# Modulated attention block with two head types, gated projection, layer norm

A Trainium2 kernel in Tile, and a series of changes to it. Each change is traced through the code, then its result is given.

The kernel normalises and modulates x, keeps it transposed as high and low parts in u_hi and u_lo, and forms queries, keys, gates and values for eight head pairs with three matmuls per product. A loop over 128 units (pair, head, query block) issues scores in scores_turn and takes up their weights in weights_turn, 2 turns later for pairs 0 and 1 and 5 turns later for the others, while generators fill in projection work between them. Pairs 0 to 3 weight keys by sigmoids and a running product, pairs 4 to 7 by a softmax with forget-gate rows read back from f_dr. Pairs 0 and 1 transpose weights on TensorE through the PSUM tile t_pair of tag "T"; later pairs transpose F16 parts by DMA, and from unit 34 on score tiles alternate between tags "S" and "T". Tile derives the waits from tile accesses and from slots per tag, with a few issue_after orders added.

## The inputs

The reference program's inputs, by name, type and shape:

~~~text
x: float32 [1, 1024, 1024]
c: float32 [1, 1024]
w_ada: float32 [1, 1024, 3072]
b_ada: float32 [1, 3072]
w_in: float32 [1, 1024, 4104]
b_f: float32 [1, 8]
w_out: float32 [1, 1024, 1024]
ln_g: float32 [1, 1024]
ln_b: float32 [1, 1024]
~~~

## The kernel

This version passes the check below. Parts that the changes do not touch are left out, as marked.

~~~python
from contextlib import ExitStack
import concourse.bass as bass
import concourse.tile as tile
from concourse import mybir
from concourse.masks import make_identity
from concourse._compat import with_exitstack
F32 = mybir.dt.float32
F32R = mybir.dt.float32r
F16 = mybir.dt.float16
BF16 = mybir.dt.bfloat16
AF = mybir.ActivationFunctionType
ALU = mybir.AluOpType
P = 128
SEQ = 1024
D = 1024
NB = 8
NPAIR = 8
HD = 64
EPS = 1e-5
ALPHA = 2.0 ** 0.25
SCALE = HD ** -0.5
MASKED = -1.0e30
BIG = 3.0e38
UP = 2.0 ** 15
FIRST_CROSSED = 2
# ... lines 26 to 43 left out
):
    nc = tc.nc
    cp = ctx.enter_context(tc.tile_pool(name="const", bufs=1))
    sb = ctx.enter_context(tc.tile_pool(name="sb", bufs=1))
    ps = ctx.enter_context(tc.tile_pool(name="ps", bufs=1, space=bass.MemoryType.PSUM))
    dr = ctx.enter_context(tc.tile_pool(name="dr", bufs=1, space=bass.MemoryType.DRAM))
    def big(tag, bufs, name, dt=F32, shape=None):
        return sb.tile(shape or [P, 1024], dt, tag=tag, bufs=bufs, name=name)
    def att_tile(name, dt=F32):
        return big("att", 6, name, dt)
    def pt_tile(name, dt=F32R, shape=None):
        return big("pt", 3, name, dt, shape or [P, 2, 1024])
    def acc_tile(name):
        return ps.tile([P, 512], F32, tag="acc", bufs=2, name=name)
    def pv_tile(name, which=0):
        return ps.tile([P, 512], F32, tag=f"pv{which}", bufs=1, name=name)
    t_pair, t_turn, s_turn = [], [0], [0]
    def t_tile(name):
        if not t_pair:
            t_pair.append(ps.tile([P, 2, 512], F32, tag="T", bufs=1, name="t_pair"))
        t_turn[0] += 1
        return t_pair[0][:, t_turn[0] % 2, :]
    def s_tile(name, one_of=1):
        s_turn[0] += one_of - 1
        return ps.tile([P, 2, 512], F32, tag="ST"[s_turn[0] % 2], bufs=1, name=name)
    RING = 5
    WARM = (4, 1, 1, 1, 1)
    NORM_ON = {6: nc.vector, 7: nc.vector}
    FGATE = 7
    FLOG = 8
    FROW = 16
    GATE = 20
    SPACE = 10
    BEHIND = 1
    NORM_SPACE = 3
    def after(*instructions):
        stack = ExitStack()
        for i in instructions:
            stack.enter_context(tc.issue_after(i.ins))
        return stack
    ident = cp.tile([P, P], F32, tag="ident", name="ident")
    make_identity(nc, ident)
    causal = cp.tile([P, P], F32, tag="causal", name="causal")
# ... lines 87 to 89 left out
    ones = cp.tile([P, 1], F32, tag="ones", name="ones")
    nc.gpsimd.memset(ones, 1.0)
    half = cp.tile([P, 1], F32R, tag="half", name="half")
    nc.gpsimd.memset(half.bitcast(F32), 0.5)
    qz = [[cp.tile([P, P], F32R, tag=f"qz{h}{b}", name=f"qz{h}{b}") for b in range(2)] for h in range(2)]
# ... lines 95 to 97 left out
    gate = cp.tile([P, D], F32, tag="gate", name="gate")
    mhalf = cp.tile([P, 1], F32, tag="mhalf", name="mhalf")
    nc.gpsimd.memset(mhalf, -0.5)
    y_dr = dr.tile([NPAIR, P, SEQ], F32, tag="y_dr", name="y_dr")
    wo_dr = dr.tile([2, NPAIR, P, D], F32, tag="wo_dr", name="wo_dr")
    f_dr = dr.tile([8, SEQ], F32, tag="f_dr", name="f_dr")
    def raw_tile(name):
        return sb.tile([P, 528], F32, tag="wraw", bufs=2, name=name)
    def ring_w(key):
        return [sb.tile([P, 528], F32R, tag=tag, bufs=RING, name=f"{tag}_{key}") for tag in ("whi", "wlo")]
    def fetch_w(key, src, n, scale=None, home=None):
        raw = raw_tile(f"raw_{key}")[:, :n]
        nc.sync.dma_start(raw, src)
# ... lines 111 to 116 left out
    def fetch_half(p, m, h):
        return fetch_w(f"{p}_{m}_{h}", w_qkg[p, m, h], 512)
    def fetch_m(p, m):
        return [fetch_half(p, m, h) for h in range(2)]
    E = mybir.EngineType
# ... lines 122 to 125 left out
    c_sb = cp.tile([P, NB], F32, tag="c_sb", name="c_sb")
    xt, wss_sb, late_x = [], [], []
    def load_x(t):
        if t == 6:
            late_x.append(pt_tile("x_67", F32))
        xi = att_tile(f"x_{t}") if t < 6 else late_x[0][:, t - 6, :]
        nc.sync.dma_start(xi, x[t * P:(t + 1) * P, :])
        xt.append(xi)
    def load_ss(kb):
        t = sb.tile([P, 2, D], F32, tag="v", bufs=3, name=f"wss_{kb}")
        step = 512 if kb == 1 else D
        for i in range(2):
            for a in range(0, D, step):
                nc.sync.dma_start(t[:, i, a:a + step], w_ss[kb, :, i, a:a + step])
        wss_sb.append(t)
    bss_sb = cp.tile([P, NB, 2], F32, tag="bss", name="bss_sb")
# ... lines 142 to 146 left out
    cm = cp.tile([P, NB], F32, tag="cm", name="cm")
    sc = cp.tile([P, NB], F32, tag="sc", name="sc")
# ... lines 149 to 151 left out
    def busy(n, acc, m=4):
        for _ in range(n):
            nc.tensor.matmul(acc.rearrange("p (a b) -> p a b", a=4)[:, :m, :], ident,
                             ident.rearrange("p (a b) -> p a b", a=1).to_broadcast([P, m, P]),
                             start=True, stop=True)
# ... lines 157 to 161 left out
    def ln_finish(st, name):
        mv = sb.tile([P, 2], F32, tag="mv", bufs=3, name=f"mv_{name}")
        aggr[0] = nc.vector.bn_aggr(mv, st)
        rs = sb.tile([P, 2], F32, tag="rs", bufs=3, name=f"rs_{name}")
        nc.gpsimd.tensor_scalar_add(rs[:, 0:1], mv[:, 1:2], EPS)
        powed[0] = nc.gpsimd.tensor_tensor(rs[:, 0:1], rs[:, 0:1], mhalf, op=ALU.pow)
        return mv, rs
    def ln_stats(src, name, behind):
        st = sb.tile([P, 3, 6], F32, tag="st", bufs=3, name=f"st_{name}")[:, :2, :]
        for h, first in enumerate(behind):
            with after(*first):
                nc.vector.bn_stats(st[:, h, :], src[:, h * 512:h * 512 + 512])
        return ln_finish(st, name)
    u_hi = [big(f"u{kb}", 1, f"uh_{kb}", F32R) for kb in range(NB)]
    u_lo = [big(f"v{kb}", 1, f"ul_{kb}", F32R) for kb in range(NB)]
    modc = cp.tile([P, NB, 2], F32, tag="modc", name="modc")
    norm = {}
    def norm_stats(t, *behind):
        mv, rs = norm[t] = ln_stats(xt[t], f"a{t}", behind or ((), ()))
        if t not in NORM_ON:
            nc.gpsimd.tensor_scalar(rs[:, 1:2], mv[:, 0:1], rs[:, 0:1], -1.0, op0=ALU.mult, op1=ALU.mult)
    def norm_x(t, a=0, b=D):
        mv, rs = norm[t]
        xs = xt[t][:, a:b]
        if t in NORM_ON:
            return NORM_ON[t].tensor_scalar(xs, xs, mv[:, 0:1], rs[:, 0:1], op0=ALU.subtract, op1=ALU.mult)
        return nc.scalar.activation(xs, xs, AF.Identity, scale=rs[:, 0:1], bias=rs[:, 1:2])
    turn_of = []
    def in_turn(make, *args):
        with after(*turn_of):
            turn_of[:] = [make(*args)]
        return turn_of[0]
    def mod_piece(kb, i, h):
        w = wss_sb[kb][:, i, h * 512:h * 512 + 512]
        so_far, then = ((t[:, kb, i:i + 1] for t in ((bss_sb, modc) if h == 0 else (modc, bss_sb))))
        return nc.vector.tensor_tensor_reduce(out=w, in0=sc_all[:, h, :], in1=w, op0=ALU.mult, op1=ALU.add, scale=1.0,
                                              scalar=so_far, accum_out=then)
    def mod_part(kb, i):
        w = wss_sb[kb][:, i, :].rearrange("p (a b) -> p a b", a=2)
        return nc.vector.tensor_tensor_reduce(out=w, in0=sc_all, in1=w, op0=ALU.mult, op1=ALU.add, scale=1.0,
                                              scalar=bss_sb[:, kb, i:i + 1], accum_out=modc[:, kb, i:i + 1])
    def mod_terms(kb, parts=(0, 1)):
        for i in parts:
            if kb == 1:
                for h in range(2):
                    in_turn(mod_piece, kb, i, h)
            else:
                in_turn(mod_part, kb, i)
    xT = {}
    def u_turn(kb, a=0, b=512, tp=None, tiles=None):
        tp = xT[kb, a] = tp or t_tile(f"xT_{kb}_{a}")
        for t in tiles or range(a // P, b // P):
            nc.tensor.transpose(tp[:, t * P - a:t * P - a + P], xt[t][:, kb * P:(kb + 1) * P], ident)
    def u_round(kb, a=0, b=512):
        full = xT[kb, a][:, :b - a]
        m = bss_sb if kb == 1 else modc
        nc.scalar.activation(u_hi[kb][:, a:b], full, AF.Identity, scale=m[:, kb, 0:1], bias=m[:, kb, 1:2])
        return nc.scalar.activation(full, full, AF.Identity, scale=m[:, kb, 0:1], bias=m[:, kb, 1:2])
    def u_split(kb):
        full = raw_tile(f"u_full_{kb}")[:, :512]
        psum = xT.pop((kb, 0))[:, :512]
        s, b = ((bss_sb if kb == 1 else modc)[:, kb, i:i + 1] for i in range(2))
        nc.scalar.activation(u_hi[kb][:, :512], psum, AF.Identity, scale=s, bias=b)
        last = nc.scalar.activation(full, psum, AF.Identity, scale=s, bias=b)
        nc.gpsimd.tensor_tensor(u_lo[kb][:, :512], full, u_hi[kb].bitcast(F32)[:, :512], op=ALU.subtract)
        return last
    def u_rest(kb, a=0, b=512):
        return nc.vector.tensor_tensor(u_lo[kb][:, a:b], xT.pop((kb, a))[:, :b - a],
                                       u_hi[kb].bitcast(F32)[:, a:b], op=ALU.subtract)
    def evac_q(p, ch, acc, qst, heads):
        s = slice(ch * 512, ch * 512 + 512)
        for h in heads:
# ... lines 234 to 236 left out
            nc.vector.scalar_tensor_tensor(qst[h][o, s], acc[r, :], SCALE, qst[h].bitcast(F32)[r, s],
                                           op0=ALU.mult, op1=ALU.subtract)
    def evac_k(p, ch, acc, kst, klo, heads):
        s = slice(ch * 512, ch * 512 + 512)
        for h in heads:
# ... lines 242 to 250 left out
    def evac_g(p, ch, acc, sg):
        s = slice(ch * 512, ch * 512 + 512)
        first = nc.scalar.activation(sg[:, s], acc, AF.Tanh, scale=0.5)
        nc.vector.scalar_tensor_tensor(sg[:, s], sg[:, s], 1.0, acc, op0=ALU.add, op1=ALU.mult)
        return first
    def m_step(acc, tiles, kt, ch):
        hi, lo = tiles[kt // 4]
        c = slice((kt % 4) * P, (kt % 4) * P + P)
        s = slice(ch * 512, ch * 512 + 512)
        nc.tensor.matmul(acc, hi[:, c], u_hi[kt][:, s], start=(kt == 0), stop=False)
        nc.tensor.matmul(acc, hi[:, c], u_lo[kt][:, s], start=False, stop=False)
        nc.tensor.matmul(acc, lo[:, c], u_hi[kt][:, s], start=False, stop=(kt == NB - 1))
    qst, kst, klo, sgt, vt = {}, {}, {}, {}, {}
    key_casts = []
    def make_q(p):
        qst[p] = [big("q", 4, f"q_{p}_{h}", F32R) for h in range(2)]
    def make_k(p):
        kst[p] = [big("k", 4, f"k_{p}_{h}", F32R) for h in range(2)]
        klo[p] = big("kl", 2, f"kl_{p}", F32R)
    def make_g(p):
        sgt[p] = big("sg", 2, f"sg_{p}")
    def evac_m(p, m, ch, acc, heads=(0, 1)):
        if m == 0:
            evac_q(p, ch, acc, qst[p], heads)
        elif m == 1:
            return evac_k(p, ch, acc, kst[p], klo[p], heads)
        else:
            return evac_g(p, ch, acc, sgt[p])
    def gen_m(p, m):
# ... lines 280 to 282 left out
        (make_q, make_k, make_g)[m](p)
        for ch in ((1, 0) if m == 2 and p >= 4 else (0, 1)):
            acc = acc_tile(f"m_{p}_{m}_{ch}")
            for kt in range(NB):
                m_step(acc, tiles, kt, ch)
# ... lines 288 to 290 left out
    fsb = cp.tile([P, 8, NB], F32, tag="fsb", name="fsb")
    flf = cp.tile([P, 1 + 8 * NB], F32, tag="flf", name="flf")
    nc.gpsimd.memset(flf[:, 0:1], 0.0)
    later = cp.tile([P, 8, NB], F32, tag="later", name="later")
    nc.gpsimd.memset(later, 1.0)
    nc.gpsimd.memset(later[:, :, 0:1], 0.0)
    v_evacs = []
    v_up, v_down, v_two = {}, {}, {}
    def gen_ranges():
        nc.gpsimd.tensor_copy(modc[:, 1, :], bss_sb[:, 1, :])
        m2 = rng[:, 0:2]
        nc.vector.tensor_reduce(out=m2, in_=modc.rearrange("p k i -> p i k"), op=ALU.max,
                                axis=mybir.AxisListType.X, apply_absolute_value=True)
        nc.vector.tensor_tensor(rng[:, 2:3], m2[:, 0:1], m2[:, 1:2], op=ALU.add)
        fr = modc.rearrange("p k i -> p (k i)")[:, :12]
        for g in range(1, 4):
            n = 528 if g == 1 else 512
            for h in range(4):
                raw = raw_tile(f"n{g}_{h}")[:, :n]
                nc.sync.dma_start(raw, w_vf[h] if g == 1 else w_v[g - 1, h])
                at = 4 * g - 4 + h
                nc.vector.tensor_tensor_reduce(out=raw, in0=raw, in1=raw, op0=ALU.mult, op1=ALU.add, scale=1.0,
                                               scalar=0.0, accum_out=fr[:, at:at + 1])
                for _ in range(NORM_SPACE):
                    yield
        row = t_tile("u_row")[0:1, :P]
        nc.tensor.transpose(row, rng[:, 2:3], ident)
        nc.vector.tensor_reduce(out=rng[0:1, 3:4], in_=row, op=ALU.max, axis=mybir.AxisListType.X)
        yield
        yield
        yield
        yield
        ps_r = t_tile("ranges")
        nc.tensor.matmul(ps_r[:, 0:1], ones[0:1, :].to_broadcast([1, P]), rng[0:1, 3:4], start=True, stop=True)
        nc.tensor.matmul(ps_r[:, 4:16], ones.to_broadcast([P, P]), fr, start=True, stop=True)
        top = rng[:, 4:5]
        nc.vector.tensor_scalar(top, ps_r[:, 0:1], 1.0e-30, None, op0=ALU.max)
        nc.vector.reciprocal(top, top)
        up, down = rng[:, 5:8], rng[:, 8:11]
        nc.vector.tensor_reduce(out=up, in_=ps_r[:, 4:16].rearrange("p (g h) -> p g h", h=4), op=ALU.add,
                                axis=mybir.AxisListType.X)
        nc.vector.tensor_scalar(up, up, 1.0e-30, None, op0=ALU.max)
        nc.gpsimd.tensor_tensor(up, up, mhalf.to_broadcast([P, 3]), op=ALU.pow)
        nc.gpsimd.tensor_scalar(up, up, top, 900.0, op0=ALU.mult, op1=ALU.mult)
        nc.vector.reciprocal(down, up)
        nc.vector.tensor_scalar(down, down, 1.0 / UP, None, op0=ALU.mult)
        for g in range(1, 4):
            v_up[g], v_down[g] = up[:, g - 1:g], down[:, g - 1:g]
    rng = bss_sb.rearrange("p k i -> p (k i)")
    def make_v(g):
        if 2 * g >= FIRST_CROSSED:
            v_two[g] = sb.tile([P, 2, NB, 256], F16, tag="v", bufs=3, name=f"v_g{g}")
            for i in range(2):
                vt[2 * g + i] = v_two[g][:, i]
            return
        for p in (2 * g, 2 * g + 1):
            vt[p] = sb.tile([P, NB, 256], F32R, tag="v", bufs=3, name=f"v_{p}")
    def v_tile(g, t, acc, quarters):
        n = 264 if g == 1 else 256
        ts_ = slice(t * P, (t + 1) * P)
        for kt in range(NB):
            hi, lo = quarters[kt // 2]
            s = slice((kt % 2) * n, (kt % 2) * n + n)
            nc.tensor.matmul(acc[:, :n], u_hi[kt][:, ts_], hi[:, s], start=(kt == 0), stop=False)
            nc.tensor.matmul(acc[:, :n], u_lo[kt][:, ts_], hi[:, s], start=False, stop=False)
            nc.tensor.matmul(acc[:, :n], u_hi[kt][:, ts_], lo[:, s], start=False, stop=(kt == NB - 1))
            if kt in (1, 3, 5):
                yield
        if g in v_two:
            v5 = v_two[g][:, :, t].rearrange("p i (x c) -> p i x c", c=HD)
            a5 = acc[:, :256].rearrange("p (i x c) -> p i x c", i=2, c=HD)
            up = v_up[g][:, 0:1]
            nc.scalar.activation(v5[:, :, 0::3, :], a5, AF.Copy, scale=up)
            for i in range(2):
                nc.vector.scalar_tensor_tensor(v5[:, i, 1:3, :], a5[:, i], up, v5[:, i, 0::3, :],
                                               op0=ALU.mult, op1=ALU.subtract)
        for i in range(0 if g in v_two else 2):
            v4 = vt[2 * g + i].rearrange("p t (x c) -> p t x c", c=HD)
            a4 = acc[:, i * P:(i + 1) * P].rearrange("p (x c) -> p x c", c=HD)
            v_evacs.append(nc.scalar.copy(v4[:, t, 0::3, :], a4))
            v_evacs.append(nc.vector.tensor_tensor(v4[:, t, 1:3, :], a4, v4.bitcast(F32)[:, t, 0::3, :],
                                                   op=ALU.subtract))
        if g == 1:
            nc.vector.tensor_tensor(fsb[:, :, t], acc[:, 256:264], bf_sb, op=ALU.add)
        yield
    def gen_v(g, quarters=None, tiles=range(NB)):
        n = 264 if g == 1 else 256
        if quarters is None:
            quarters = []
            for h in range(4):
                src = w_vf[h] if g == 1 else w_v[g - (g > 1), h]
                quarters.append(fetch_w(f"v{g}_{h}", src, 2 * n))
        yield
        yield
# ... lines 385 to 388 left out
    def gen_forget():
        ff = fsb.rearrange("p h t -> p (h t)")
        ab = cp.tile([P, 64], F32, tag="fab", name="fab")
        lf = flf[:, 1:]
        nc.vector.scalar_tensor_tensor(ab, ff, -1.0, ff, op0=ALU.mult, op1=ALU.max)
        for _ in range(FGATE):
            yield
# ... lines 396 to 402 left out
        with after(*lows[-1:]):
            nc.vector.scalar_tensor_tensor(lf, ff, 0.0, ab, op0=ALU.min, op1=ALU.add)
        pre = ff
        nc.vector.tensor_tensor_scan(pre, flf[:, 0:64], later.rearrange("p h t -> p (h t)"), initial=0.0,
                                     op0=ALU.add, op1=ALU.mult)
        for _ in range(FROW):
            yield
        scratch = att_tile("fscratch")
        tri, fr = scratch[:, :P], scratch[:64, P:2 * P]
        nc.gpsimd.memset(tri, 1.0)
        nc.gpsimd.affine_select(out=tri, in_=tri, pattern=[[1, P]], base=0,
                                channel_multiplier=-1, compare_op=ALU.is_ge, fill=0.0)
        f_ps = s_tile("f_ps", 2)
        fp = f_ps[:, 0, :64]
        nc.tensor.matmul(fp, tri, lf, start=True, stop=False)
        nc.tensor.matmul(fp, ones.to_broadcast([P, P]), pre, start=False, stop=True)
        fc = cp.tile([P, 64], F32, tag="fab", name="fc")
        nc.scalar.activation(fc, fp, AF.Copy, scale=-1.0)
        yield
        yield
        ft = f_ps[:64, 1, :P]
        nc.tensor.transpose(ft, fc, ident)
        nc.scalar.copy(fr, ft)
        nc.sync.dma_start(f_dr.rearrange("h (t p) -> (h t) p", p=P), fr)
        yield
    fb = {}
    def load_fb(hh):
        fb[hh] = att_tile(f"fb_{hh}")
        nc.scalar.dma_start(fb[hh], f_dr[hh:hh + 1, :].to_broadcast([P, SEQ]))
    st_w, st_pt = {}, {}
    zq = {}
    turn = [0, 0]
    def att_query(u):
        p, h, i = u
        zq[u] = z = qz[h][turn[h] % 2]
        turn[h] += 1
        r = slice(h * HD, h * HD + HD)
        nc.scalar.copy(z[r, :], qst[p][h].bitcast(F32)[r, i * P:i * P + P])
    homes, parts_at = {}, []
    HOMES = ((1, 12), (2, 0), (1, 0), (0, 0))
    LAST_HOMES = ((1, 12), (4, 8), (2, 0), (4, 0), (1, 0), (0, 0), (0, 0), (4, 0))
    def home(n):
        if n not in homes:
            homes[n] = (pt_tile(f"home_{n}", F16, [P, 2 * NB, 256]) if n < 3 else
                        sb.tile([P, 2 * NB, 256], F16, tag="v", bufs=3, name=f"home_{n}"))
        return homes[n]
    def place(taken, spaces, n):
        def last_use(c):
            return max((t for t, (m, a, b) in enumerate(taken) if m == c[0] and a < c[1] + n and c[1] < b), default=-1)
        m, a = min(((m, a) for m, lo, hi in spaces for a in range(lo, hi - n + 1)), key=last_use)
        taken.append((m, a, a + n))
        return home(m)[:, a:a + n, :]
    def two_parts(u):
        two = place(parts_at, ((3, 0, 16), (2, 8, 16)), u[2] + 1)
        return two.rearrange("p b (x c) -> p b x c", x=2)
    def cross(u, two):
        p, h, i = u
        j, qo = i // 2, (i % 2) * P
        if (p, h, j) not in st_pt:
            m, a = (LAST_HOMES if p == NPAIR - 1 else HOMES)[j if p < NPAIR - 1 else 2 * j + h]
            st_pt[p, h, j] = home(m)[:, a:a + 4 * j + 4, :]
        sent[:] = [nc.sync.dma_start(st_pt[p, h, j][:, :2 * i + 2, qo:qo + P],
                                     two.rearrange("p b x c -> p (b x c)"), transpose=True)]
    owed, sent, stores = [], [], []
    def pay(*last):
        while owed:
            owed.pop(0)(*last)
    def send(k):
        while stores and stores[0][0] < k:
            with after(*sent):
                nc.sync.dma_start(*stores.pop(0)[1:])
    masks, scaled, lows, gates = [], [], [], []
    def att_causal(u):
        p, h, i = u
        if p >= 4:
            if not masks:
                masks.append(pv_tile("causal_ps", 1)[:, :P])
                nc.vector.tensor_copy(masks[0], causal)
            f = fb[2 * (p - 4) + h]
            dg = slice(i * P, i * P + P)
            nc.vector.tensor_tensor(f[:, dg], f[:, dg], masks[0], op=ALU.add)
    def att_scores(u, following):
        p, h, i = u
        z = zq.pop(u)
        ke = (i + 1) * P
        ns = 1 if ke <= 512 else 2
        w = ke // ns
        qs = slice(i * P, i * P + P)
        if p >= 4:
            f = fb[2 * (p - 4) + h]
        S = s_tile(f"S_{p}_{h}_{i}", 1 if k_of[u] < 16 * FIRST_CROSSED + LAG else 2)
        halves = range(ns) if p >= 4 else range(ns)[::-1]
        for s in halves:
            ks = slice(s * w, s * w + w)
            nc.tensor.matmul(S[:, s, :w], qst[p][h][:, qs], kst[p][h][:, ks], start=True, stop=False)
            nc.tensor.matmul(S[:, s, :w], z, klo[p][:, ks], start=False, stop=True)
        v3 = lambda a: a[:, :ke].rearrange("p (a b) -> p a b", a=ns)
        if p >= 4:
            a = att_tile(f"a_{p}_{h}_{i}")
            nm = sb.tile([P, 1], F32, tag="nm", bufs=4, name=f"nm_{p}_{h}_{i}")
            l = sb.tile([P, 1], F32, tag="l", bufs=4, name=f"l_{p}_{h}_{i}")
            with after(*lows):
                reduced = nc.vector.tensor_tensor_reduce(out=v3(a), in0=S[:, :ns, :w], in1=v3(f),
                                               op0=ALU.add, op1=ALU.min, scale=-1.0, scalar=BIG,
                                               accum_out=nm)
            pay(reduced)
            if following:
                att_causal(following)
            nc.scalar.activation(a[:, :ke], a[:, :ke], AF.Exp, scale=-1.0, bias=nm, accum_out=l)
            nc.vector.reciprocal(l, l)
            nc.vector.tensor_scalar(l, l, UP, None, op0=ALU.mult)
            two = two_parts(u)
            hi, lo = two[:, :, 0, :], two[:, :, 1, :]
            ab = a[:, :ke].rearrange("p (b c) -> p b c", c=P)
            scaled[:] = [*scaled[-3:], nc.scalar.activation(hi, ab, AF.Copy, scale=l)]
            def rest(last):
                with after(last):
                    lows[:] = [nc.vector.scalar_tensor_tensor(lo, ab, l, hi, op0=ALU.mult, op1=ALU.subtract)]
                cross(u, two)
            owed.append(rest)
        else:
            kp = att_tile(f"kp_{p}_{h}_{i}")
            be = att_tile(f"be_{p}_{h}_{i}")
            with after(*key_casts):
                for s in halves:
                    nc.scalar.activation(kp[:, s * w:s * w + w], S[:, s, :w], AF.Sigmoid, scale=-1.0)
            key_casts.clear()
            last_act = nc.scalar.activation(v3(be), S[:, :ns, :w], AF.Sigmoid)
            gates[:] = [last_act]
            lo = ke - w
            rv = kp[:, lo:ke][:, ::-1]
            last_dve = nc.vector.tensor_tensor_scan(rv, rv, floor[:, :ke - lo], initial=0.0,
                                                    op0=ALU.mult, op1=ALU.max)
            if lo:
                rv = kp[:, :lo][:, ::-1]
                last_dve = nc.vector.tensor_tensor_scan(rv, rv, floor[:, P:P + 1].to_broadcast([P, lo]),
                                                        initial=kp[:, lo:lo + 1], op0=ALU.mult, op1=ALU.max)
            nc.gpsimd.tensor_tensor(be[:, :ke - 1], be[:, :ke - 1], kp[:, 1:ke], op=ALU.mult)
            nc.gpsimd.memset(be[:, ke - 1:ke], 0.0)
            if p < FIRST_CROSSED:
                st_w[u] = be
            else:
                bb = be[:, :ke].rearrange("p (b c) -> p b c", c=P)
                def rest(last, act=None):
                    two = two_parts(u)
                    hi, lo = two[:, :, 0, :], two[:, :, 1, :]
                    with after(*[act] if act else ()):
                        nc.scalar.activation(hi, bb, AF.Copy, scale=UP)
                    with after(last):
                        lows[:] = [nc.vector.scalar_tensor_tensor(lo, bb, UP, hi, op0=ALU.mult, op1=ALU.subtract)]
                    cross(u, two)
                pay(last_dve, last_act)
                owed.append(rest)
            return last_act, last_dve
    def att_transpose(u, between=()):
        p, h, i = u
        a = st_w.pop(u)
        j, qo = i // 2, (i % 2) * P
        for g in range((i // 4) + 1):
            n = min(4, i + 1 - 4 * g)
            if (p, h, j, g) not in st_pt:
                st_pt[p, h, j, g] = pt_tile(f"pt_{p}_{h}_{j}_{g}", F32R, [P, 2, 4, 256])
            hi, lo = (st_pt[p, h, j, g][:, x] for x in range(2))
            tp = t_tile(f"T_{p}_{h}_{i}_{g}")
            for b in range(n):
                kb = 4 * g + b
                nc.tensor.transpose(tp[:, b * P:(b + 1) * P], a[:, kb * P:(kb + 1) * P], ident)
            t3 = tp[:, :n * P].rearrange("p (a b) -> p a b", a=n)
            nc.scalar.copy(hi[:, :n, qo:qo + P], t3)
            lows[:] = [nc.vector.tensor_tensor(lo[:, :n, qo:qo + P], t3, hi.bitcast(F32)[:, :n, qo:qo + P],
                                               op=ALU.subtract)]
            while between:
                att_pv(*between.pop(0))
    y_last, summed, now = [], [], [0]
    def att_pv(p, h, j):
        acc = pv_tile(f"pv_{p}_{h}_{j}")
        last = 2 * j + 1
        if p >= FIRST_CROSSED:
            pt = st_pt[p, h, j]
            for kb in range(last + 1):
                q0 = P if kb == last else 0
                for x_ in range(2):
                    nc.tensor.matmul(acc[:, q0:256], vt[p][:, kb, h * P:(h + 1) * P], pt[:, 2 * kb + x_, q0:],
                                     start=(kb == 0 and x_ == 0), stop=(kb == last and x_ == 1))
            if p < 4:
                summed.append((acc, p, h, j))
            else:
                att_sum(acc, p, h, j)
            return
        acc2 = acc.rearrange("p (a b) -> p a b", a=2)
        for kb in range(last + 1):
            pt = st_pt[p, h, j, kb // 4][:, :, kb % 4]
            q0 = P if kb == last else 0
            nc.tensor.matmul(acc2[:, :, q0:], vt[p][:, kb, h * P:(h + 1) * P], pt[:, :, q0:],
                             start=(kb == 0), stop=(kb == last))
        if p < 4:
            summed.append((acc, p, h, j))
        else:
            att_sum(acc, p, h, j)
    def att_sum(acc, p, h, j):
# ... lines 603 to 605 left out
        ty = sb.tile([P, 512], F32, tag="ty", bufs=2, name=f"ty_{p}_{h}_{j}")
# ... lines 607 to 627 left out
    def chain(gens):
        for g in gens:
            yield from g
# ... lines 631 to 638 left out
    START = ((0, 0), (0, 1), (0, 2), (1, 0), (1, 1))
    NW = 4
# ... lines 641 to 644 left out
    def start_raw(n):
        if used[0] % 2 == 0:
            raws.append(big("qk"[len(raws) // 4], 4, f"raws_{len(raws)}"))
        a = used[0] % 2 * 512
        used[0] += n
        return raws[-1][:, a:a + n * 512]
    def load_w4(kb, n=1):
        raw = start_raw(n).rearrange("p (m c) -> p m c", m=NW)
        src = w_qkg.rearrange("p m h k c -> (p m) h k c")[0:NW, kb // 4, :, kb % 4 * P:(kb % 4 + n) * P]
        nc.sync.dma_start(raw, src.rearrange("m k c -> k m c"))
        for d in range(n):
            raw_w["k", kb + d] = raw[:, :, d * P:(d + 1) * P]
    def load_w1(h, raw=None):
        raw = start_raw(1) if raw is None else raw
        nc.sync.dma_start(raw, w_qkg[START[NW][0], START[NW][1], h])
        raw_w["h", h] = raw.rearrange("p (m c) -> p m c", m=4)
    def start_split(key):
        if key[0] == "h" or key[1] < 3:
            hi, lo = ring_w("st" + key[0] + str(key[1]))
# ... lines 664 to 672 left out
        split_at[key] = (in_turn(nc.vector.tensor_copy, h3, raw_w[key]) if key == ("k", 1)
                         else nc.scalar.copy(h3, raw_w[key]),
                         nc.gpsimd.tensor_tensor(l3, raw_w[key], h3.bitcast(F32), op=ALU.subtract))
    def start_steps(ns, accs, kb, a=0, b=512, parts=(0, 1), ends=None):
        first, last = ends or (kb == 0, kb == NB - 1)
        s = slice(a, b)
# ... lines 679 to 705 left out
    FIRST = 256
# ... lines 707 to 724 left out
    ALL = range(NW + 1)
    v0_w, v0_raw = {}, {}
    spare = big("sg", 2, "v0_w2", F32R)
    v0_home = {2: (spare[:, :512], spare[:, 512:]),
               3: [sb.tile([P, 512], F32R, tag="ty", bufs=2, name=f"v0_w3_{x}") for x in range(2)]}
    def v0_load(n):
        if n == 0:
            home = sb.tile([P, 4, 512], F32R, tag="v", bufs=3, name="v0_home")
            v0_home.update({m: (home[:, 2 * m], home[:, 2 * m + 1]) for m in range(2)})
        v0_raw[n] = start_raw(1)
        nc.sync.dma_start(v0_raw[n], w_v[0, n])
    def v0_split(n):
        hi, lo = v0_w[n] = v0_home[n]
        nc.scalar.copy(hi, v0_raw[n])
        nc.gpsimd.tensor_tensor(lo, v0_raw[n], hi.bitcast(F32), op=ALU.subtract)
# ... lines 740 to 802 left out
    def load_gate(kt):
        wg[kt] = att_tile(f"wg_{kt}")
        nc.sync.dma_start(wg[kt], w_gate[kt])
    def gate_term(kt, h):
        s = slice(h * 512, h * 512 + 512)
        if kt == 0:
            nc.vector.tensor_scalar(gate[:, s], wg[kt][:, s], sc[:, 0:1], None, op0=ALU.mult)
        else:
            nc.vector.scalar_tensor_tensor(gate[:, s], wg[kt][:, s], sc[:, kt:kt + 1], gate[:, s],
                                           op0=ALU.mult, op1=ALU.add)
# ... lines 813 to 834 left out
    def late_round(kb):
        u_turn(kb, 512, 1024)
        return u_round(kb, 512, 1024), u_rest(kb, 512, 1024)
    make_g(0)
    late_acc = s_tile("st_late")
    def v_first(t, acc):
        for _ in v_tile(0, t, acc, v0_w):
            pass
# ... lines 843 to 893 left out
    bf_sb = cp.tile([P, 8], F32, tag="bf", name="bf_sb")
    nc.sync.dma_start(bf_sb, b_f.to_broadcast([P, 8]))
    start_order.__exit__(None, None, None)
    wo = {}
    def load_wo(pr):
        hi = big(f"u{pr}", 1, f"woh_{pr}", F32R)
        lo = big(f"v{pr}", 1, f"wol_{pr}", F32R)
        nc.sync.dma_start(hi.bitcast(F32), wo_dr[0, pr])
        nc.sync.dma_start(lo.bitcast(F32), wo_dr[1, pr])
        wo[pr] = (hi, lo)
    def gen_split_out():
        for pr in range(NPAIR):
            for h in range(2):
                s = slice(h * 512, h * 512 + 512)
                with after(*scaled[BEHIND:BEHIND + 1]):
                    hi, lo = fetch_w(f"o{pr}_{h}", w_out[pr * P:(pr + 1) * P, s], 512, gate[:, s])
                stores.append((now[0] - 1, wo_dr[0, pr, :, s], hi.bitcast(F32)[:, :512]))
                stores.append((now[0] - 1, wo_dr[1, pr, :, s], lo.bitcast(F32)[:, :512]))
                for _ in range(SPACE):
                    yield
    lgb = {}
    def load_ln():
        for i, src in enumerate((ln_g, ln_b)):
            lgb[i] = big("q", 4, f"lngb_{i}")
            nc.sync.dma_start(lgb[i], src.to_broadcast([P, D]))
    y_t = {}
    def load_y(t):
        ts_ = slice(t * P, (t + 1) * P)
        for p0, n in ((0, 4), (4, 3)):
            raw = raw_tile(f"yr_{t}_{p0}")[:, :n * P]
            nc.sync.dma_start(raw.rearrange("p (a q) -> p a q", q=P),
                              y_dr[p0:p0 + n, :, ts_].rearrange("a p q -> p a q"))
            hi, lo = y_t[t, p0 // 4] = ring_w(f"y_{t}_{p0}")
            nc.gpsimd.tensor_scalar(hi[:, :n * P], raw, 1.0, 1.0, op0=ALU.mult, op1=ALU.mult)
            nc.gpsimd.tensor_tensor(lo[:, :n * P], raw, hi.bitcast(F32)[:, :n * P], op=ALU.subtract)
    o_acc = {}
    OUT_ORDER = (6, 7, 4, 5, 2, 3, 0, 1)
    def groups(t):
        return ((0, 512), (512, 768), (768, 1024)) if t == OUT_ORDER[-1] else ((0, 512), (512, 1024))
    def o_step(t, h, pr):
        if pr == 0:
            o_acc[t, h] = s_tile(f"o_{t}_{h}", 2)[:, 0, :] if h == 2 else acc_tile(f"o_{t}_{h}")
        acc = o_acc[t, h]
        if pr == NPAIR - 1:
            yh, yl = (v[:, t * P:(t + 1) * P] for v in y_last)
        else:
            yh, yl = (v[:, pr % 4 * P:][:, :P] for v in y_t[t, pr // 4])
        hi, lo = wo[pr]
        s = slice(*groups(t)[h])
        acc = acc[:, :s.stop - s.start]
        nc.tensor.matmul(acc, yh, hi[:, s], start=(pr == 0), stop=False)
        nc.tensor.matmul(acc, yl, hi[:, s], start=False, stop=False)
        nc.tensor.matmul(acc, yh, lo[:, s], start=False, stop=(pr == NPAIR - 1))
    res = {}
    def o_half(t, h):
        ts_ = slice(t * P, (t + 1) * P)
        s = slice(*groups(t)[h])
        ng = len(groups(t))
        if h == 0:
            xr = big("k", 4, f"xr_{t}")
            nc.sync.dma_start(xr, x[ts_, :])
            res[t] = (att_tile(f"r_{t}"), xr, sb.tile([P, 3, 6], F32, tag="st", bufs=3, name=f"st_b{t}")[:, :ng, :])
        r, xr, st = res[t]
        last = t == OUT_ORDER[-1]
        acc = o_acc[t, h][:, :s.stop - s.start]
        to = acc if last else r[:, s]
        nc.vector.scalar_tensor_tensor(to, xr[:, s], ALPHA, acc, op0=ALU.mult, op1=ALU.add)
        nc.vector.bn_stats(st[:, h, :], to)
        if h == ng - 1:
            mv, rs = ln_finish(st, f"b{t}")
            cuts = [slice(*g) for g in groups(t)]
            mid = [o_acc[t, j][:, :c.stop - c.start] if last else r[:, c] for j, c in enumerate(cuts)]
            def first(j):
                nc.vector.scalar_tensor_tensor(mid[j], mid[j], mv[:, 0:1], lgb[0][:, cuts[j]],
                                               op0=ALU.subtract, op1=ALU.mult)
            def second(c, m):
                nc.vector.scalar_tensor_tensor(r[:, c], m, rs[:, 0:1], lgb[1][:, c], op0=ALU.mult, op1=ALU.add)
            def shared(c, m):
                nc.scalar.activation(r[:, c], m, AF.Copy, scale=rs[:, 0:1])
                nc.gpsimd.tensor_tensor(r[:, c], r[:, c], lgb[1][:, c], op=ALU.add)
            if not last:
                for j in range(2):
                    first(j)
                    second(cuts[j], mid[j])
                    if t not in OUT_ORDER[:2]:
                        nc.sync.dma_start(out[ts_, cuts[j]], r[:, cuts[j]])
                if t in OUT_ORDER[:2]:
                    nc.sync.dma_start(out[ts_, :], r)
                return
            for j in (1, 0, 2):
                first(j)
            shared(cuts[1], mid[1])
            c = cuts[2]
            cut = c.stop - 96
            shared(slice(cut, c.stop), mid[2][:, cut - c.start:])
            second(cuts[0], mid[0])
            second(slice(c.start, cut), mid[2][:, :cut - c.start])
            nc.scalar.dma_start(out[ts_, cuts[0]], r[:, cuts[0]])
            rest = slice(cuts[1].start, c.stop)
            nc.sync.dma_start(out[ts_, rest], r[:, rest])
    def gen_out_first(t):
        for h in range(2):
            for pr in range(NPAIR - 1):
                o_step(t, h, pr)
                yield
    def gen_out_last(t):
        for h in range(2):
            o_step(t, h, NPAIR - 1)
            o_half(t, h)
            yield
    def gen_out(t):
        for h in range(len(groups(t))):
            for pr in range(NPAIR):
                o_step(t, h, pr)
                if pr == NPAIR - 1:
                    o_half(t, h)
                yield
# ... lines 1011 to 1035 left out
    FILL = (52, 72, 68, 68, 72, 72, 58, 16)
    LEAD = 2
    LAG = 2
    LAG_CROSSED = 5
    W0 = 100.0
    OUT0 = 4
    TAIL = (2, 2, 2, 2, 2, 2, 4, 4, 4, 4, 8)
    G7 = 6
    HELD = {4: (1, 1), 5: (0, 0), 6: (1, 0), 10: (0, 1)}
    FIRST_UNITS = 5
    YLOAD = (6, 9, 12, 14, 16)
    done = [0]
    def fill(want):
        while done[0] < want:
            done[0] += 1
            next(fillers, None)
    def order(p):
        if p == 0:
            return [(p, h, i + d) for i in (0, 4) for h in range(2) for d in range(4)]
        if p < FIRST_CROSSED:
            return [(p, h, i) for h in range(2) for i in range(NB)]
        if p < 4:
            return [(p, h, i + d) for h in range(2) for i in (6, 4, 2, 0) for d in range(2)]
        if p < NPAIR - 1:
            return [(p, h, i) for h in range(2) for i in reversed(range(NB))]
        return [(p, h, i + d) for i in reversed(range(0, NB, 2)) for h in range(2) for d in (1, 0)]
    units = [u for p in range(NPAIR) for u in order(p)]
    k_of = {u: k for k, u in enumerate(units)}
    want = [0.0]
    for p in range(NPAIR):
        size = [W0 + u[2] + 1 for u in order(p)]
        if p == 0:
            size[:FIRST_UNITS] = [1.5 * w for w in size[:FIRST_UNITS]]
        if p == NPAIR - 1:
            size = [1] * G7 + [0] * (16 - G7)
        for w in size:
            for _ in range(2):
                want.append(want[-1] + FILL[p] * w / (2 * sum(size)))
    want += [want[-1]] * 16
    due = {}
    for k, u in enumerate(units):
        due.setdefault(k + (LAG if u[0] < FIRST_CROSSED else LAG_CROSSED), []).append(u)
    seen = set()
    ready = []
    LAST = 16 * (NPAIR - 1)
    tail = chain([gen_out_first(6), gen_out_last(6)] + [gen_out(t) for t in OUT_ORDER[1:]])
    fill(4)
    def weights_turn(k):
        now[0] = k
        if k >= len(units):
            pay(*lows)
        while ready and k not in due:
            att_pv(*ready.pop(0))
        for u in due.get(k, ()):
            if u[0] < FIRST_CROSSED:
                att_transpose(u, ready)
            else:
                while ready:
                    att_pv(*ready.pop(0))
            seen.add(u)
            if (u[0], u[1], u[2] ^ 1) in seen:
                ready.append((u[0], u[1], u[2] // 2))
                if u[0] >= FIRST_CROSSED:
                    att_pv(*ready.pop(0))
    def scores_turn(k):
        if k < len(units):
            if k == 16 * 4 - 1:
                load_fb(0)
                load_fb(1)
            if k == 0:
                att_query(units[0])
            issued = att_scores(units[k], units[k + 1] if k + 1 < len(units) else None)
            if k == 16 * 4 - 1:
                att_causal(units[k + 1])
            if k in HELD:
                m, h = HELD[k]
# ... lines 1112 to 1145 left out
_OUTS = [((1024, 1024), 'float32')]
# ... lines 1147 to 1158 left out
    def cols(n, p):
        o = base[n][p // 4] + (p % 4) * 128
        return w_in[:, o:o + 128]
    m = np.stack([np.stack([cols(n, p) for n in 'qkg'], 0) for p in range(8)], 0)
    a['w_qkg'] = m.reshape(8, 3, 2, 4, 128, 128).transpose(0, 1, 2, 4, 3, 5).reshape(8, 3, 2, 128, 512)
    def quarter(w):
        n = w.shape[1]
        return w.reshape(4, 2, 128, n).transpose(0, 2, 1, 3).reshape(4, 128, 2 * n)
# ... lines 1167 to 1174 left out
def kernel(**inputs):
# ... lines 1176 to 1182 left out
    for name, v in _layout(inputs).items():
        a = _np.ascontiguousarray(v)
        arrays[f"in_{name}_dram"] = a
        args.append(nc.dram_tensor(f"in_{name}_dram", a.shape, _mybir.dt.from_np(a.dtype), kind="ExternalInput").ap())
    for i, (shape, dtype) in enumerate(_OUTS):
        dt = _mybir.dt.from_np(_np.dtype(dtype))
        args.append(nc.dram_tensor(f"out_{i}_dram", shape, dt, kind="ExternalOutput").ap())
# ... lines 1190 to 1194 left out
~~~

## The check

Each version is built for the chip and then run in the instruction-level simulator with its race detector on. The run must end, and the outputs must be finite and agree with the reference within bounds. A version can fail by a data race (a PSUM bank conflict among them), a semaphore race, a deadlock, NaN or inf, wrong values, a read of memory that it has not written, or a refusal by the build. The simulator fills memory that was never written with NaN and refuses most reads of bytes that still belong to an earlier tile. Tile gives a tile its slot at its first write; tiles of one tag take their slots in the order in which the code first writes them, while other ready work may be reordered; a deadlock over slots is found when the kernel is built.

## Change 1, to the kernel above

~~~diff
--- before.py
+++ after.py
@@ -438,36 +438,31 @@
         turn[h] += 1
         r = slice(h * HD, h * HD + HD)
         nc.scalar.copy(z[r, :], qst[p][h].bitcast(F32)[r, i * P:i * P + P])
-    homes, parts_at = {}, []
-    HOMES = ((1, 12), (2, 0), (1, 0), (0, 0))
-    LAST_HOMES = ((1, 12), (4, 8), (2, 0), (4, 0), (1, 0), (0, 0), (0, 0), (4, 0))
-    def home(n):
-        if n not in homes:
-            homes[n] = (pt_tile(f"home_{n}", F16, [P, 2 * NB, 256]) if n < 3 else
-                        sb.tile([P, 2 * NB, 256], F16, tag="v", bufs=3, name=f"home_{n}"))
-        return homes[n]
-    def place(taken, spaces, n):
-        def last_use(c):
-            return max((t for t, (m, a, b) in enumerate(taken) if m == c[0] and a < c[1] + n and c[1] < b), default=-1)
-        m, a = min(((m, a) for m, lo, hi in spaces for a in range(lo, hi - n + 1)), key=last_use)
-        taken.append((m, a, a + n))
-        return home(m)[:, a:a + n, :]
+    room, room_at, unsent = [], [0], []
     def two_parts(u):
-        two = place(parts_at, ((3, 0, 16), (2, 8, 16)), u[2] + 1)
-        return two.rearrange("p b (x c) -> p b x c", x=2)
+        n = 2 * (u[2] + 1) * P
+        if not room or u == ROOMS[len(room)]:
+            room.append(sb.tile([P, 4 * SEQ], F16, tag="v", bufs=3, name=f"room_{len(room)}"))
+            room_at[0] = 0
+        if room_at[0] + n > 4 * SEQ:
+            room_at[0] = 0
+        two = room[-1][:, room_at[0]:room_at[0] + n]
+        room_at[0] += n
+        t4 = two.rearrange("p (b x c) -> p b x c", x=2, c=P)
+        return two, t4[:, :, 0, :], t4[:, :, 1, :]
     def cross(u, two):
         p, h, i = u
         j, qo = i // 2, (i % 2) * P
         if (p, h, j) not in st_pt:
-            m, a = (LAST_HOMES if p == NPAIR - 1 else HOMES)[j if p < NPAIR - 1 else 2 * j + h]
-            st_pt[p, h, j] = home(m)[:, a:a + 4 * j + 4, :]
-        sent[:] = [nc.sync.dma_start(st_pt[p, h, j][:, :2 * i + 2, qo:qo + P],
-                                     two.rearrange("p b x c -> p (b x c)"), transpose=True)]
+            st_pt[p, h, j] = pt_tile(f"pt_{p}_{h}_{j}", F16, [P, 2 * NB, 256])
+        unsent.append((st_pt[p, h, j][:, :2 * i + 2, qo:qo + P], two))
     owed, sent, stores = [], [], []
     def pay(*last):
         while owed:
             owed.pop(0)(*last)
     def send(k):
+        while unsent:
+            sent[:] = [nc.sync.dma_start(*unsent.pop(0), transpose=True)]
         while stores and stores[0][0] < k:
             with after(*sent):
                 nc.sync.dma_start(*stores.pop(0)[1:])
@@ -490,7 +485,7 @@
         qs = slice(i * P, i * P + P)
         if p >= 4:
             f = fb[2 * (p - 4) + h]
-        S = s_tile(f"S_{p}_{h}_{i}", 1 if k_of[u] < 16 * FIRST_CROSSED + LAG else 2)
+        S = s_tile(f"S_{p}_{h}_{i}", 1 if p < FIRST_CROSSED else 2)
         halves = range(ns) if p >= 4 else range(ns)[::-1]
         for s in halves:
             ks = slice(s * w, s * w + w)
@@ -511,8 +506,7 @@
             nc.scalar.activation(a[:, :ke], a[:, :ke], AF.Exp, scale=-1.0, bias=nm, accum_out=l)
             nc.vector.reciprocal(l, l)
             nc.vector.tensor_scalar(l, l, UP, None, op0=ALU.mult)
-            two = two_parts(u)
-            hi, lo = two[:, :, 0, :], two[:, :, 1, :]
+            two, hi, lo = two_parts(u)
             ab = a[:, :ke].rearrange("p (b c) -> p b c", c=P)
             scaled[:] = [*scaled[-3:], nc.scalar.activation(hi, ab, AF.Copy, scale=l)]
             def rest(last):
@@ -544,8 +538,7 @@
             else:
                 bb = be[:, :ke].rearrange("p (b c) -> p b c", c=P)
                 def rest(last, act=None):
-                    two = two_parts(u)
-                    hi, lo = two[:, :, 0, :], two[:, :, 1, :]
+                    two, hi, lo = two_parts(u)
                     with after(*[act] if act else ()):
                         nc.scalar.activation(hi, bb, AF.Copy, scale=UP)
                     with after(last):
@@ -913,9 +906,9 @@
                     yield
     lgb = {}
     def load_ln():
-        for i, src in enumerate((ln_g, ln_b)):
-            lgb[i] = big("q", 4, f"lngb_{i}")
-            nc.sync.dma_start(lgb[i], src.to_broadcast([P, D]))
+        lgb[0] = sb.tile([P, 2, D], F32, tag="v", bufs=3, name="lngb")
+        nc.sync.dma_start(lgb[0][:, 0, :], ln_g.to_broadcast([P, D]))
+        nc.sync.dma_start(lgb[0][:, 1, :], ln_b.to_broadcast([P, D]))
     y_t = {}
     def load_y(t):
         ts_ = slice(t * P, (t + 1) * P)
@@ -964,13 +957,13 @@
             cuts = [slice(*g) for g in groups(t)]
             mid = [o_acc[t, j][:, :c.stop - c.start] if last else r[:, c] for j, c in enumerate(cuts)]
             def first(j):
-                nc.vector.scalar_tensor_tensor(mid[j], mid[j], mv[:, 0:1], lgb[0][:, cuts[j]],
+                nc.vector.scalar_tensor_tensor(mid[j], mid[j], mv[:, 0:1], lgb[0][:, 0, cuts[j]],
                                                op0=ALU.subtract, op1=ALU.mult)
             def second(c, m):
-                nc.vector.scalar_tensor_tensor(r[:, c], m, rs[:, 0:1], lgb[1][:, c], op0=ALU.mult, op1=ALU.add)
+                nc.vector.scalar_tensor_tensor(r[:, c], m, rs[:, 0:1], lgb[0][:, 1, c], op0=ALU.mult, op1=ALU.add)
             def shared(c, m):
                 nc.scalar.activation(r[:, c], m, AF.Copy, scale=rs[:, 0:1])
-                nc.gpsimd.tensor_tensor(r[:, c], r[:, c], lgb[1][:, c], op=ALU.add)
+                nc.gpsimd.tensor_tensor(r[:, c], r[:, c], lgb[0][:, 1, c], op=ALU.add)
             if not last:
                 for j in range(2):
                     first(j)
@@ -1055,12 +1048,12 @@
         if p < FIRST_CROSSED:
             return [(p, h, i) for h in range(2) for i in range(NB)]
         if p < 4:
-            return [(p, h, i + d) for h in range(2) for i in (6, 4, 2, 0) for d in range(2)]
+            return [(p, h, i + d) for h in range(2) for i in (0, 6, 2, 4) for d in range(2)]
         if p < NPAIR - 1:
-            return [(p, h, i) for h in range(2) for i in reversed(range(NB))]
+            return [(p, h, i + d) for h in range(2) for i in (6, 0, 4, 2) for d in (1, 0)]
         return [(p, h, i + d) for i in reversed(range(0, NB, 2)) for h in range(2) for d in (1, 0)]
     units = [u for p in range(NPAIR) for u in order(p)]
-    k_of = {u: k for k, u in enumerate(units)}
+    ROOMS = (order(FIRST_CROSSED)[0], order(6)[0], None)
     want = [0.0]
     for p in range(NPAIR):
         size = [W0 + u[2] + 1 for u in order(p)]
@@ -1084,8 +1077,6 @@
         now[0] = k
         if k >= len(units):
             pay(*lows)
-        while ready and k not in due:
-            att_pv(*ready.pop(0))
         for u in due.get(k, ()):
             if u[0] < FIRST_CROSSED:
                 att_transpose(u, ready)
~~~

Crossed weights move from fixed homes into "v"-tag room tiles and "pt" tiles per pair of query blocks, transposes queue in unsent, lngb joins "v", and unit order and score-tile alternation change. Two things are to be checked: whether every use of t_pair is over before an S tile claims tag "T", and whether room tiles, v tiles and lngb can each get a "v" slot without a cycle.

`s_tile` adds `one_of - 1` to `s_turn[0]` and picks `"ST"[s_turn[0] % 2]`. With `1 if p < FIRST_CROSSED else 2`, units 0 to 31 stay on "S", and unit 32, (2, 0, 0), moves to "T". That tag has `bufs=1`, and `t_pair` holds the slot. `att_transpose` takes a `t_tile` for every unit of pairs 0 and 1, and `due` places unit k at k + `LAG`: unit 30 at turn 32, unit 31 at turn 33.

So the first matmul into S_2_0_0 waits for the one "T" slot. The slot returns after the last access to `t_pair`, which belongs to unit 31 in turn 33, written after the scores of turn 32. Transposes are matmuls, and the kernel's `tc.manual_schedule(engines={E.PE})` makes TensorE issue its instructions in the order in which the code writes them. Unit 31's eight transposes stand behind the blocked matmul, which closes the circle.

Tag "v" adds no circle. `room_0` follows v_0, v_g2 follows v_1, v_g3 follows v_g1, and room_1 and `lngb` follow room_0 and v_g2; no earlier tile waits on a later one. The build deadlocks over "T".

Verdict: it deadlocks.

Result: the version deadlocked.

~~~text
DeadlockException: Deadlock detected!
Tile causal_ps_3866 (needed by I-3867, InstTensorCopy from kernel.py::475) is waiting for a slot of tag 'pv1' of pool 'ps' (bufs=1); all of that tag's slots are held by floor_861.
Tile raw_3_2_1_2948 (needed by I-2949, InstDMACopy from kernel.py::110) is waiting for a slot of tag 'wraw' of pool 'sb' (bufs=2); all of that tag's slots are held by raw_3_1_1_2769, raw_3_2_0_2942.
Tile whi_3_1_1_2771 (needed by I-2773, InstTensorScalarPtr from kernel.py::114) is waiting for a slot of tag 'whi' of pool 'sb' (bufs=5); all of that tag's slots are held by whi_2_2_0_2390, whi_2_2_1_2396, whi_3_0_0_2572, whi_3_0_1_2578, whi_3_1_0_2765.
Tile S_2_0_0_2464 (needed by I-2465, InstMatmult from kernel.py::492) is waiting for a slot of tag 'T' of pool 'ps' (bufs=1); all of that tag's slots are held by t_pair_147.
[cut]
~~~

## Change 2, to the kernel above

~~~diff
--- before.py
+++ after.py
@@ -495,7 +495,10 @@
         for s in halves:
             ks = slice(s * w, s * w + w)
             nc.tensor.matmul(S[:, s, :w], qst[p][h][:, qs], kst[p][h][:, ks], start=True, stop=False)
-            nc.tensor.matmul(S[:, s, :w], z, klo[p][:, ks], start=False, stop=True)
+            masked = p == NPAIR - 1 and s == ns - 1
+            nc.tensor.matmul(S[:, s, :w], z, klo[p][:, ks], start=False, stop=not masked)
+            if masked:
+                nc.tensor.matmul(S[:, s, w - P:w], ident, causal, start=False, stop=True)
         v3 = lambda a: a[:, :ke].rearrange("p (a b) -> p a b", a=ns)
         if p >= 4:
             a = att_tile(f"a_{p}_{h}_{i}")
@@ -506,7 +509,7 @@
                                                op0=ALU.add, op1=ALU.min, scale=-1.0, scalar=BIG,
                                                accum_out=nm)
             pay(reduced)
-            if following:
+            if following and following[0] < NPAIR - 1:
                 att_causal(following)
             nc.scalar.activation(a[:, :ke], a[:, :ke], AF.Exp, scale=-1.0, bias=nm, accum_out=l)
             nc.vector.reciprocal(l, l)
~~~

For the last pair, the causal mask is added to S in PSUM by a matmul of ident and causal, in place of att_causal's addition to f. Two things are to be checked: whether S[:, s, w - P:w] is exactly the diagonal key block within an open accumulation group, and whether every unit of each pair from 4 on receives the mask.

Here `ke = (i + 1) * P` and `w = ke // ns`, so the last piece, `s == ns - 1`, ends at key ke, and `S[:, s, w - P:w]` covers keys i * P to ke: the block that `att_causal` calls `dg`. Each `S[:, s, :]` is 512 fp32, one 2 KiB bank, so the `start=True` of one piece leaves the other alone. The first matmul of the piece writes columns 0 to w; the third has `start=False` and addresses columns inside them. By the Trainium skill ("PSUM — Partial Sum Buffer") it adds where the written bit is set. `ident` transposed times `causal` is `causal`, and `stop` moves to this matmul through `not masked`. The first place holds.

Unit 64 gets its mask from `att_causal(units[k + 1])` at turn 63. Units 65 to 111 get theirs from `att_scores` of units 64 to 110, since `following[0]` is below 7. That is 48 units, pairs 4 to 6. Unit 111's following unit is in pair 7 and is skipped, and the 16 units of pair 7 each issue the masked matmul. Every unit of pairs 4 to 7 is masked exactly once.

Verdict: it passes the check.

Result: the version passed the check.

## Change 3, to the kernel above

~~~diff
--- before.py
+++ after.py
@@ -302,17 +302,10 @@
         nc.vector.tensor_reduce(out=m2, in_=modc.rearrange("p k i -> p i k"), op=ALU.max,
                                 axis=mybir.AxisListType.X, apply_absolute_value=True)
         nc.vector.tensor_tensor(rng[:, 2:3], m2[:, 0:1], m2[:, 1:2], op=ALU.add)
-        fr = modc.rearrange("p k i -> p (k i)")[:, :12]
-        for g in range(1, 4):
-            n = 528 if g == 1 else 512
-            for h in range(4):
-                raw = raw_tile(f"n{g}_{h}")[:, :n]
-                nc.sync.dma_start(raw, w_vf[h] if g == 1 else w_v[g - 1, h])
-                at = 4 * g - 4 + h
-                nc.vector.tensor_tensor_reduce(out=raw, in0=raw, in1=raw, op0=ALU.mult, op1=ALU.add, scale=1.0,
-                                               scalar=0.0, accum_out=fr[:, at:at + 1])
-                for _ in range(NORM_SPACE):
-                    yield
+        yield
+        yield
+        yield
+        yield
         row = t_tile("u_row")[0:1, :P]
         nc.tensor.transpose(row, rng[:, 2:3], ident)
         nc.vector.tensor_reduce(out=rng[0:1, 3:4], in_=row, op=ALU.max, axis=mybir.AxisListType.X)
@@ -320,22 +313,30 @@
         yield
         yield
         yield
-        ps_r = t_tile("ranges")
-        nc.tensor.matmul(ps_r[:, 0:1], ones[0:1, :].to_broadcast([1, P]), rng[0:1, 3:4], start=True, stop=True)
-        nc.tensor.matmul(ps_r[:, 4:16], ones.to_broadcast([P, P]), fr, start=True, stop=True)
-        top = rng[:, 4:5]
-        nc.vector.tensor_scalar(top, ps_r[:, 0:1], 1.0e-30, None, op0=ALU.max)
-        nc.vector.reciprocal(top, top)
-        up, down = rng[:, 5:8], rng[:, 8:11]
-        nc.vector.tensor_reduce(out=up, in_=ps_r[:, 4:16].rearrange("p (g h) -> p g h", h=4), op=ALU.add,
-                                axis=mybir.AxisListType.X)
+        top = t_tile("u_top")[:, 0:1]
+        nc.tensor.matmul(top, ones[0:1, :].to_broadcast([1, P]), rng[0:1, 3:4], start=True, stop=True)
+        nc.vector.tensor_scalar(rng[:, 4:5], top, 1.0e-30, None, op0=ALU.max)
+        nc.vector.reciprocal(rng[:, 4:5], rng[:, 4:5])
+    def squares(g, quarters):
+        n = 528 if g == 1 else 512
+        fr = rng[:, 5:9]
+        for h, (hi, lo) in enumerate(quarters):
+            hf = hi.bitcast(F32)[:, :n]
+            sq = v_two[g].rearrange("p i t c -> p (i t c)").bitcast(BF16)[:, -n:]
+            nc.vector.tensor_tensor_reduce(out=sq, in0=hf, in1=hf, op0=ALU.mult, op1=ALU.add, scale=1.0,
+                                           scalar=0.0, accum_out=fr[:, h:h + 1])
+    def range_of_v(g):
+        fp = t_tile(f"v_range_{g}")[:, :4]
+        nc.tensor.matmul(fp, ones.to_broadcast([P, P]), rng[:, 5:9], start=True, stop=True)
+        up, down = (rng[:, c:c + 1] for c in (7 + 2 * g, 8 + 2 * g))
+        nc.vector.tensor_reduce(out=up, in_=fp, op=ALU.add, axis=mybir.AxisListType.X)
         nc.vector.tensor_scalar(up, up, 1.0e-30, None, op0=ALU.max)
-        nc.gpsimd.tensor_tensor(up, up, mhalf.to_broadcast([P, 3]), op=ALU.pow)
-        nc.gpsimd.tensor_scalar(up, up, top, 900.0, op0=ALU.mult, op1=ALU.mult)
+        nc.gpsimd.tensor_tensor(up, up, mhalf, op=ALU.pow)
+        nc.gpsimd.tensor_tensor(up, up, rng[:, 4:5], op=ALU.mult)
+        nc.vector.tensor_scalar(up, up, 900.0, None, op0=ALU.mult)
         nc.vector.reciprocal(down, up)
         nc.vector.tensor_scalar(down, down, 1.0 / UP, None, op0=ALU.mult)
-        for g in range(1, 4):
-            v_up[g], v_down[g] = up[:, g - 1:g], down[:, g - 1:g]
+        v_up[g], v_down[g] = up, down
     rng = bss_sb.rearrange("p k i -> p (k i)")
     def make_v(g):
         if 2 * g >= FIRST_CROSSED:
@@ -357,6 +358,8 @@
             if kt in (1, 3, 5):
                 yield
         if g in v_two:
+            if t == 0:
+                range_of_v(g)
             v5 = v_two[g][:, :, t].rearrange("p i (x c) -> p i x c", c=HD)
             a5 = acc[:, :256].rearrange("p (i x c) -> p i x c", i=2, c=HD)
             up = v_up[g][:, 0:1]
~~~

The separate weight loads for the V ranges are dropped; squares is to sum the fetched quarters, and range_of_v computes each group's scale at its first V tile. Two things are to be checked: whether squares fills rng[:, 5:9] for each group before range_of_v reads it, and whether t_pair still holds its "T" slot whenever range_of_v takes a t_tile.

`range_of_v` multiplies `ones` by `rng[:, 5:9]`, which `squares` is meant to fill. The diff defines `squares` and adds no call, and untouched lines cannot know the new name. `rng` is a view of `bss_sb`, so the scales would come from start values of the modulation sums. That is a fault in the scales, and it could show only when the kernel runs; the build meets the next one first.

`t_tile` always returns a half of `t_pair`, the holder of the one "T" slot. `range_of_v(g)` now takes one in `v_tile` at t = 0 for g = 1, 2 and 3. v_g3 serves pairs 6 and 7, and home_3, v_g2 and v_g1 hold the three "v" slots through pair 3, so `v_tile(3, 0)` is work behind unit 34. Unit 34, (2, 0, 4), is the first score tile with `one_of` 2 and asks for "T".

S_2_0_4 waits for `t_pair` to be released. The release needs `range_of_v(3)`'s matmul and reduction. That matmul stands behind S_2_0_4's on TensorE, which the kernel's `tc.manual_schedule(engines={E.PE})` holds to the order in which the code writes its instructions. The circle is closed.

Verdict: it deadlocks.

Result: the version deadlocked.

~~~text
DeadlockException: Deadlock detected!
Tile causal_ps_3839 (needed by I-3840, InstTensorCopy from kernel.py::483) is waiting for a slot of tag 'pv1' of pool 'ps' (bufs=1); all of that tag's slots are held by floor_861.
Tile whi_3_2_0_2922 (needed by I-2924, InstTensorScalarPtr from kernel.py::114) is waiting for a slot of tag 'whi' of pool 'sb' (bufs=5); all of that tag's slots are held by whi_2_2_1_2361, whi_3_0_0_2560, whi_3_0_1_2566, whi_3_1_0_2741, whi_3_1_1_2747.
Tile raw_4_0_0_3075 (needed by I-3076, InstDMACopy from kernel.py::110) is waiting for a slot of tag 'wraw' of pool 'sb' (bufs=2); all of that tag's slots are held by raw_3_2_0_2920, raw_3_2_1_2926.
Tile S_2_0_4_2526 (needed by I-2527, InstMatmult from kernel.py::500) is waiting for a slot of tag 'T' of pool 'ps' (bufs=1); all of that tag's slots are held by t_pair_147.
[cut]
~~~

## Change 4, to the kernel above

~~~diff
--- before.py
+++ after.py
@@ -913,9 +913,9 @@
                     yield
     lgb = {}
     def load_ln():
-        for i, src in enumerate((ln_g, ln_b)):
-            lgb[i] = big("q", 4, f"lngb_{i}")
-            nc.sync.dma_start(lgb[i], src.to_broadcast([P, D]))
+        lgb[0] = sb.tile([P, 2, D], F32, tag="v", bufs=3, name="lngb")
+        nc.sync.dma_start(lgb[0][:, 0, :], ln_g.to_broadcast([P, D]))
+        nc.sync.dma_start(lgb[0][:, 1, :], ln_b.to_broadcast([P, D]))
     y_t = {}
     def load_y(t):
         ts_ = slice(t * P, (t + 1) * P)
@@ -932,7 +932,7 @@
         return ((0, 512), (512, 768), (768, 1024)) if t == OUT_ORDER[-1] else ((0, 512), (512, 1024))
     def o_step(t, h, pr):
         if pr == 0:
-            o_acc[t, h] = s_tile(f"o_{t}_{h}", 2)[:, 0, :] if h == 2 else acc_tile(f"o_{t}_{h}")
+            o_acc[t, h] = (t_tile if h == 2 else acc_tile)(f"o_{t}_{h}")
         acc = o_acc[t, h]
         if pr == NPAIR - 1:
             yh, yl = (v[:, t * P:(t + 1) * P] for v in y_last)
@@ -964,13 +964,13 @@
             cuts = [slice(*g) for g in groups(t)]
             mid = [o_acc[t, j][:, :c.stop - c.start] if last else r[:, c] for j, c in enumerate(cuts)]
             def first(j):
-                nc.vector.scalar_tensor_tensor(mid[j], mid[j], mv[:, 0:1], lgb[0][:, cuts[j]],
+                nc.vector.scalar_tensor_tensor(mid[j], mid[j], mv[:, 0:1], lgb[0][:, 0, cuts[j]],
                                                op0=ALU.subtract, op1=ALU.mult)
             def second(c, m):
-                nc.vector.scalar_tensor_tensor(r[:, c], m, rs[:, 0:1], lgb[1][:, c], op0=ALU.mult, op1=ALU.add)
+                nc.vector.scalar_tensor_tensor(r[:, c], m, rs[:, 0:1], lgb[0][:, 1, c], op0=ALU.mult, op1=ALU.add)
             def shared(c, m):
                 nc.scalar.activation(r[:, c], m, AF.Copy, scale=rs[:, 0:1])
-                nc.gpsimd.tensor_tensor(r[:, c], r[:, c], lgb[1][:, c], op=ALU.add)
+                nc.gpsimd.tensor_tensor(r[:, c], r[:, c], lgb[0][:, 1, c], op=ALU.add)
             if not last:
                 for j in range(2):
                     first(j)
~~~

The layer-norm vectors move from two "q" tiles into one "v" tile, lngb, and the last output tile's third accumulator comes from t_tile instead of s_tile. Two things are to be checked: whether lngb can get a "v" slot beside home_3, home_4 and the last v tile without a cycle, and whether t_pair can still be written in the tail given the S tiles under tag "T".

`lngb` is 8 KiB per partition, like home_3, home_4 and v_g3, and only `o_half` reads it. The line that calls `load_ln` is not printed, so its place before or after home_4 in tag "v" is not settled here; the second place decides whichever is written first.

`t_tile` returns a half of `t_pair`, which holds the only "T" slot. `groups(1)` has three ranges because `OUT_ORDER[-1]` is 1, so `o_step(1, 2, pr)` now writes 24 matmuls into `t_pair` in the tail. The slot returns only after those and the reads of `o_half`. Unit 34, (2, 0, 4), is the first score tile to pass `one_of` 2 and needs "T".

The circle: S_2_0_4 waits for `t_pair`. `t_pair` waits for o_1_2, whose step pr = 7 reads `y_last`, pair 7's output. Query block 1 of it needs `att_pv(7, 0, 0)` and so units 124 and 125. Their consecutive `s_tile` calls alternate tags, so one takes "T". Tiles of a tag are first written in code order, so that one stands behind S_2_0_4. Nothing in the circle can move, and the build deadlocks.

Verdict: it deadlocks.

Result: the version deadlocked.

~~~text
DeadlockException: Deadlock detected!
Tile causal_ps_3866 (needed by I-3867, InstTensorCopy from kernel.py::480) is waiting for a slot of tag 'pv1' of pool 'ps' (bufs=1); all of that tag's slots are held by floor_861.
Tile whi_3_2_0_2957 (needed by I-2959, InstTensorScalarPtr from kernel.py::114) is waiting for a slot of tag 'whi' of pool 'sb' (bufs=5); all of that tag's slots are held by whi_2_2_1_2396, whi_3_0_0_2595, whi_3_0_1_2601, whi_3_1_0_2776, whi_3_1_1_2782.
Tile raw_4_0_0_3110 (needed by I-3111, InstDMACopy from kernel.py::110) is waiting for a slot of tag 'wraw' of pool 'sb' (bufs=2); all of that tag's slots are held by raw_3_2_0_2955, raw_3_2_1_2961.
Tile S_2_0_4_2561 (needed by I-2562, InstMatmult from kernel.py::497) is waiting for a slot of tag 'T' of pool 'ps' (bufs=1); all of that tag's slots are held by t_pair_147.
[cut]
~~~
